# A change to a kernel

A Trainium2 kernel in raw Bass. Each change is traced through the code before it is run; then its result is given, and at the end why.

## The inputs

From the reference program:

~~~python
D_MODEL = 1024
BATCH = 1
SEQ = 256
DEPTH = 4
CHUNK = 64
N_MIXERS = 3
A_HEADS = 16
A_HEAD_DIM = D_MODEL // A_HEADS
A_LEFT_CHUNKS = 8
A_BAND = (A_LEFT_CHUNKS + 1) * CHUNK
A_REL_CLIP = 128
B_HEADS = 4
B_KEY_DIM = D_MODEL // 2
B_VAL_DIM = D_MODEL
B_HK = B_KEY_DIM // B_HEADS
B_HV = B_VAL_DIM // B_HEADS
B_GATE_RANK = 16
B_GATE_TAU = 16.0
C_HEADS = 8
C_HEAD_DIM = D_MODEL // (2 * C_HEADS)
C_Q_BLOCK = 128
T5_BUCKETS = 32
T5_MAX_DIST = 128
FFN_HIDDEN = ((8 * D_MODEL + 3 * 256 - 1) // (3 * 256)) * 256
DN_ALPHA = (2.0 * DEPTH) ** 0.25
DN_BETA = (8.0 * DEPTH) ** -0.25
N_A = (DEPTH + 2) // 3
N_B = (DEPTH + 1) // 3
N_C = DEPTH // 3
LN_EPS = 1e-5
RMS_EPS = 1e-6
DEPTH_2 = 1
N_MEM = 256
A_HEADS_2 = 8
A_HEAD_DIM_2 = 64
A_WIDTH = A_HEADS_2 * A_HEAD_DIM_2
IDX_HEADS = 8
IDX_DIM = 64
TOPK_MAX = 256
Q_BLOCK = 128
CONV_WIDTH = 512
CONV_K = 3
X_HEADS = 4
X_HEAD_DIM = D_MODEL // X_HEADS
D_FF = 2816
ROPE_THETA = 10000.0
EPS = 1e-6
_drawn_inputs = setup_inputs
def setup_inputs(seed=0):
    out = dict(first_inputs(seed))
    for name, value in second_inputs(seed + 1).items():
        if name != "x":
            out[name + "_2"] = value
    return out
def setup_inputs(seed=0):
    import zlib
    import numpy as np
    out = dict(_drawn_inputs(seed))
    spreads = {}
    factors = {'a_rel_bias': 4.552,
     'b_b_g': 3.72,
     'b_g_norm': 6.476,
     'c_lam_q2': 3.849,
     'c_lam_k2': 2.903,
     'c_g_norm': 7.308,
     'ffn2_pre_g_2': 2.928,
     'ffn2_post_g_2': 4.27}
    for name, (base, spread) in spreads.items():
        noise = np.random.default_rng([zlib.crc32(name.encode()), seed]).standard_normal(out[name].shape)
        drawn = base * np.exp(spread * noise) if base else spread * noise
        out[name] = __import__('jax').numpy.asarray(drawn.astype(out[name].dtype))
    for name, factor in factors.items():
        out[name] = (out[name] * factor).astype(out[name].dtype)
    return out
~~~

## The kernel

This version passes the check below. Parts that the changes do not touch are left out, as marked.

~~~python
import math
from contextlib import ExitStack
import numpy as np
import concourse.bass as bass
from concourse import mybir
F32 = mybir.dt.float32
F32R = mybir.dt.float32r
ALU = mybir.AluOpType
ACT = mybir.ActivationFunctionType
AX = mybir.AxisListType
P = 128
D = 1024
S = 256
NB = S // P
KD = D // P
CH = 64
# ... lines 17 to 29 left out
A_H = 16
C_H = 8
# ... lines 32 to 38 left out
HEADS = (0, 2, 1, 3)
# ... lines 40 to 43 left out
    def next(self, *events):
        self.count += self.step
        for event in events:
            if self.counting:
                assert event not in self.value, event
                self.value[event] = self.count
            assert self.value[event] == self.count, event
        return self.sem, self.step
    def at(self, event):
        return self.sem, (self.value.get(event, 1) if self.counting else self.value[event])
# ... lines 54 to 66 left out
def build_program(nc, ins, out):
    with ExitStack() as ctx:
# ... lines 69 to 76 left out
        turned = signal("turned")
        w_hi_full = signal("w_hi_full")
        x_hi_full = signal("x_hi_full")
        act_step = signal("act_step")
        w_lo_full = signal("w_lo_full")
        x_lo_full = signal("x_lo_full")
        dve_step = signal("dve_step")
        pool_step = signal("pool_step")
# ... lines 85 to 104 left out
        ident = sbuf("ident", [P, P])
# ... lines 106 to 111 left out
        bank = [ctx.enter_context(nc.psum_tensor(f"bank{i}", [P, 1024], F32)) for i in range(4)]
        def half(i):
            return bank[i // 2][:, 512 * (i % 2):512 * (i % 2) + 512]
# ... lines 115 to 118 left out
        def units_cols(w, c0, n, rows=D):
            for c in range(n):
                unit(w, 0, rows, c0 + c * 256, 256)
        def units_rows(w, rows, c0=0):
# ... lines 123 to 134 left out
        for st in STAGES:
# ... lines 136 to 171 left out
        def parts(n):
            _, tiles, cols = units[n]
# ... lines 174 to 238 left out
        at = {}
        mem_scope = ExitStack()
        for st in STAGES:
# ... lines 242 to 269 left out
        for st in STAGES:
# ... lines 271 to 280 left out
        before = dict(zip(STAGES, ("in", *STAGES[:-1])))
# ... lines 282 to 297 left out
        def with_fills(jobs, start, fills):
            left = list(start)
            order = []
            for what, n in attention_order(jobs):
                if what == "fill":
                    order += [left.pop(0) for _ in range(min(fills(n, left), len(left)))]
# ... lines 304 to 308 left out
            8, [("F", i) for i in range(5, 16)] + out_plan, lambda n, left: {-2: 1, -1: 2}.get(n, 1))
        order_x = [("F", i) for i in range(4)] + with_fills(
            4, [("F", i) for i in range(4, 8)] + out_plan[:3], lambda n, left: 2 if left and left[0][0] == "F" else 1 if n >= 2 else 0)
        order_d = with_fills(4, [("F", i) for i in range(14, 28)], lambda n, left: {-2: 1, -1: 4}.get(n, 2))
        jobs_gb = [(g, b) for g in range(4) for b in range(NB)]
        jobs_bg = [(b, g) for b in range(NB) for g in range(2)]
        def tensor_program(e):
            emptied = [[] for _ in range(8)]
            split_seen = set()
            def clear(*banks):
                for k in banks:
                    for s, event in emptied[k]:
                        e.wait_ge(*s.at(event))
                    emptied[k] = []
            def take(u):
# ... lines 324 to 327 left out
            def half_F(u, m, x, k0, bk):
                w, (_, tiles, cols) = take(u), units[u]
                if m == 0:
                    clear(bk)
                ps = half(bk).rearrange("p (m n) -> p m n", n=S)
                for t in range(tiles):
                    for i, (wi, ai) in enumerate(PASSES):
                        mm = e.matmul(ps[:, m, :], w[wi][:, t, m * P:(m + 1) * P], x[ai][:, k0 + t, :],
                                      start=t == 0 and i == 0, stop=t == tiles - 1 and i == 2)
                if m == cols // P - 1:
                    mm.then_inc(*psum_full.next(("unit", u)))
            def rows(u, x, b, k0, psums, opens, closes, events, halves=(0, 1)):
                w, (_, tiles, cols) = take(u), units[u]
                for c in halves:
# ... lines 342 to 344 left out
                    for t in range(tiles):
                        for i, (ai, wi) in enumerate(PASSES):
                            mm = e.matmul(psums[c][:, 0:width], x[ai][:, k0 + t, b * P:(b + 1) * P], w[wi][:, t, 512 * c:512 * c + width],
                                          start=opens and t == 0 and i == 0, stop=closes and t == tiles - 1 and i == 2)
                if events:
                    mm.then_inc(*psum_full.next(*events))
            def turn(src, key, banks, tiles, ready):
                for q in range(0, tiles, 4):
                    n = min(4, tiles - q)
                    bk = banks[(q // 4) % len(banks)]
                    clear(bk)
                    for s, event in ready[min(q // 4, len(ready) - 1)]:
                        e.wait_ge(*s.at(event))
                    for j in range(n):
                        tr = e.transpose(half(bk)[:, j * P:(j + 1) * P], src[:, (q + j) * P:(q + j + 1) * P], ident[:, :])
                    tr.then_inc(*turned.next((key, q // 4)))
                    emptied[bk] = [(x_lo_full, (key, q // 4))]
# ... lines 362 to 371 left out
            def x_ready(st, *blocks):
                for b in blocks:
                    e.wait_ge(*x_lo_full.at(((before[st], b), 1)))
            def ext_products(*keys):
                for key in keys:
                    bk = ext_bank[key]
                    e.wait_ge(*tables_full[key].at(key))
                    clear(bk)
                    if key == "c":
                        mm = e.matmul(half(bk)[0:C_H, :], tab_c, sel_c, start=True, stop=True)
                    else:
                        for k, n in enumerate((P, P, 1)):
                            mm = e.matmul(half(bk)[0:A_H, :], tab_a[int(key[1])][0:n, k, :], sel_a[0:n, k, :], start=k == 0, stop=k == 2)
                    mm.then_inc(*psum_full.next(("ext", key)))
# ... lines 386 to 431 left out
            def ffn(st):
                f, u0 = at[st], first[st]
                for b in range(NB):
                    x_ready(st, b)
                    clear(2 * b, 2 * b + 1)
                    for k in range(4):
                        ps = half(2 * b + k % 2)[:, 256 * (k // 2):256 * (k // 2) + 256]
# ... lines 439 to 446 left out
                for c in range(2, FT):
                    r = c % 2
                    for k in range(2):
                        if c == 2 and k == 1:
                            for b in range(NB):
                                turn(f.hf[:, b, :], (st, "late", b), (4 + b,), 4, [[(dve_step, (st, "h", b))]])
                        for m in range(2):
                            half_F(u0 + 2 * c + k, m, xT, 0, 2 * k + r)
                    emptied[r] = [(act_step, (st, "silu", c))]
                    emptied[2 + r] = [(dve_step, (st, "h", c))]
                def ready(s, b):
                    if s < 2:
                        e.wait_ge(*x_lo_full.at(((st, "late", 1), 0)))
                    else:
                        e.wait_ge(*x_lo_full.at((st, "h", s)))
                close(st, f.hT, ready)
# ... lines 463 to 474 stand in the diff
                    pos = slice(64 * (HEADS[sl] % 2), 64 * (HEADS[sl] % 2) + 64)
                    for kb in range(b + 1):
                        mm = e.matmul(ps[pos, HEADS[sl] // 2, :], values_of(kb, HEADS[sl]), at[st].soft.pT[:, n % 2, kb, sl, :],
                                      start=kb == 0, stop=kb == b)
                mm.then_inc(*psum_full.next((st, "values", n)))
                emptied[6] = [(x_lo_full, (st, "o", n))]
            def mixer_ac(st):
                a, u0 = at[st], first[st]
                uo = closing[st][0]
                clear(0, 1, 2, 3)
                opening(st, xT, lambda b: x_ready(st, b), lambda: hand_on(before[st], 1), lambda c: act_step if c else dve_step)
# ... lines 486 to 493 stand in the diff
                    if what == "F":
                        half_F(u0 + 4 + n // 2, n % 2, xT, 0, (n // 2) % 4)
                        if n % 2:
                            emptied[(n // 2) % 4] = [(act_step, (st, "qk", n // 2))]
                    elif what == "score":
# ... lines 499 to 501 left out
                        clear(4, 5)
                        for sl in range(4):
# ... lines 504 to 507 left out
                            mm = e.matmul(half(4 + sl // 2)[:, 256 * (sl % 2):256 * (sl % 2) + nk],
                                          a.qT[pos, g % 2, h, b * P:(b + 1) * P], a.kT[pos, g % 2, h, 0:nk], start=True, stop=True)
                        mm.then_inc(*psum_full.next((st, "score", n)))
                        emptied[4] = emptied[5] = [(dve_step, (st, "minus max", n, 3))]
                    elif what == "turn":
                        turn_p(st, n, 2 if st == "c" else 4, jobs_gb[n][1] + 1)
                    elif what == "values":
                        g, b = jobs_gb[n]
                        if n == 0:
                            e.wait_ge(*dve_step.at((st, "v", 1, 0)))
# ... lines 518 to 532 stand in the diff
                            heads_to_rows(st, n, b, lambda kb, h, g=g: a.v[:, kb, 64 * (4 * g + h):64 * (4 * g + h) + 64])
                    elif what == "out":
                        s, b = n
                        out_ready(s, b)
                        if s == 0:
                            clear(2 * b, 2 * b + 1)
                        rows(uo + s, a.aT, b, 2 * s, acc[b], s == 0, False, [("unit", uo + s)] if b else [])
                close(st, a.aT, out_ready, [n for _, n in out_plan])
            def mixer_b():
# ... lines 542 to 545 left out
                emptied[0] = [(act_step, (st, "k", 0))]
# ... lines 547 to 550 left out
                for k in range(KD):
                    mm = e.matmul(half(4)[0:16, 0:S], m.g1[:, k, :], xf[:, k, :], start=k == 0, stop=k == KD - 1)
                mm.then_inc(*psum_full.next((st, "low")))
# ... lines 554 to 559 left out
                for h in range(4):
                    mm = e.matmul(bank[3][:, 256 * h:256 * h + 256], m.g2[:, h * P:(h + 1) * P], m.low[:, :], start=True, stop=True)
                mm.then_inc(*psum_full.next((st, "gate")))
# ... lines 563 to 575 left out
                for b in range(NB):
                    clear(4 + b)
                    for h in range(4):
                        tr = e.transpose(half(4 + b)[:, h * P:(h + 1) * P], m.kT[:, h, b * P:(b + 1) * P], ident[:, :])
                    tr.then_inc(*turned.next((st, "kd", b)))
                    emptied[4 + b] = [(act_step, (st, "kd", b))]
                def chunk_kv(n):
# ... lines 583 to 588 left out
                    for h in range(4):
                        mm = e.matmul(bank[2 + n % 2][:, 256 * h:256 * h + 256], m.kd[at_rows, b, h, :], m.v[at_rows, b, 256 * h:256 * h + 256],
                                      start=True, stop=True)
                    mm.then_inc(*psum_full.next((st, "kv", n)))
                    emptied[b0] = emptied[b0 + 1] = [(dve_step, (st, "state", n))]
                def readout(n):
# ... lines 595 to 600 left out
                    for h in range(4):
                        mm = e.matmul(bank[b][at_rows, 256 * h:256 * h + 256], m.qT[:, h, n * CH:(n + 1) * CH], m.state[:, n % 2, h, :],
                                      start=True, stop=True)
                    mm.then_inc(*psum_full.next((st, "read", n)))
# ... lines 605 to 620 left out
            def mixer_d():
# ... lines 622 to 632 left out
                def to_features(b):
                    e.wait_ge(*dve_step.at((st, "rope", b)))
                    for k, c0 in enumerate((0, 640)):
                        clear(4 + k)
                        for t in range(4):
                            tr = e.transpose(half(4 + k)[:, t * P:(t + 1) * P], m.rope[:, b, c0 + t * P:c0 + (t + 1) * P], ident[:, :])
# ... lines 639 to 653 left out
                for b in range(NB):
                    nk = P * (b + 1)
                    for g in range(2):
                        clear(4, 5)
                        for sl in range(4):
                            h = 4 * g + HEADS[sl]
                            pos = slice(64 * (h % 2), 64 * (h % 2) + 64)
                            mm = e.matmul(half(4 + sl // 2)[:, 256 * (sl % 2):256 * (sl % 2) + nk], m.qiT[pos, h // 2, b * P:(b + 1) * P], m.kiT[pos, 0:nk],
# ... lines 662 to 668 left out
                for what, n in order_d:
# ... lines 670 to 674 left out
                    if what == "score":
                        clear(4, 5)
                        for sl in range(4):
                            h = 4 * g + HEADS[sl]
                            pos = slice(64 * (h % 2), 64 * (h % 2) + 64)
                            mm = e.matmul(half(4 + sl // 2)[:, 256 * (sl % 2):256 * (sl % 2) + nk], m.qaT[pos, h // 2, b * P:(b + 1) * P], m.kaT[pos, 0:nk],
# ... lines 681 to 705 left out
            def mixer_x():
                st, m, u0 = "x", at["x"], first["x"]
                uo = closing[st][0]
                e.wait_ge(*x_lo_full.at((("mem", 1, 4), 0)))
# ... lines 710 to 716 left out
                for what, n in order_x:
# ... lines 718 to 722 left out
                    if what == "out":
                        s, b = n
                        e.wait_ge(*x_lo_full.at((st, "o", 2 * (s // 2) + b)))
# ... lines 726 to 730 left out
                    if what == "score":
                        e.wait_ge(*act_step.at((st, "q", 2 * g + 1)))
                        clear(4)
                        for q in range(2):
                            for k in range(2):
                                mm = e.matmul(half(4)[:, 256 * q:256 * q + 256], m.qT[:, 4 * g + 2 * q + k, b * P:(b + 1) * P], m.kT[:, 4 * g + 2 * q + k, :],
                                              start=k == 0, stop=k == 1)
                        mm.then_inc(*psum_full.next((st, "score", n)))
# ... lines 739 to 741 left out
                    elif what == "values":
# ... lines 743 to 745 left out
                        e.wait_ge(*act_step.at((st, "pT", n, 1)))
                        for q in range(2):
                            for d in range(2):
                                for kb in range(2):
                                    c0 = 256 * (2 * g + q) + d * P
                                    mm = e.matmul(half(5)[:, (2 * q + d) * P:(2 * q + d + 1) * P], m.v[:, kb, c0:c0 + P], m.soft.pT[:, n % 2, kb, q, :],
                                                  start=kb == 0, stop=kb == 1)
                        mm.then_inc(*psum_full.next((st, "values", n)))
                        emptied[5] = [(x_lo_full, (st, "o", n))]
                def ready(s, b):
                    e.wait_ge(*x_lo_full.at((st, "o", 2 * (s // 2) + b)))
# ... lines 757 to 770 left out
        def scalar_program(e):
            split = [0]
            def hi_to(n):
                while split[0] <= min(n, len(units) - 1):
                    u = split[0]
                    _, tiles, cols = units[u]
                    if u >= SPLIT_SLOTS:
                        e.wait_ge(*psum_full.at(("unit", u - SPLIT_SLOTS)))
                    e.wait_ge(*raw_full[u % RAW_SLOTS].at(u))
                    e.activation(w_hi[u % SPLIT_SLOTS][:, 0:tiles * cols], raw[u % RAW_SLOTS][:, 0:tiles * cols], ACT.Copy).then_inc(*w_hi_full.next(u))
                    split[0] += 1
            def turned_hi(dst, block, key, tiles, t0, banks, gain=None):
                for q in range(0, tiles, 4):
                    n = min(4, tiles - q)
                    ps = half(banks[(q // 4) % len(banks)])[:, 0:n * P].rearrange("p (t n) -> p t n", n=P)
                    hi = dst[0][:, t0 + q:t0 + q + n, block * P:(block + 1) * P]
                    e.wait_ge(*turned.at((key, q // 4)))
                    if gain is None:
                        e.activation(hi, ps, ACT.Copy).then_inc(*x_hi_full.next((key, q // 4)))
                    else:
                        for j in range(n):
                            a = e.activation(hi[:, j, :], ps[:, j, :], ACT.Copy, scale=gain[:, q + j:q + j + 1])
                        a.then_inc(*x_hi_full.next((key, q // 4)))
            def hand_on(st, b):
                if st == "in":
                    turned_hi(xT, b, ("in", b), KD, 0, (4 + 2 * b, 5 + 2 * b))
                else:
                    turned_hi(xT, b, (st, b), KD, 0, (4, 5), pre_gain[pre_norms[st]] if st in pre_norms else None)
            def gather(st, b, c):
                if st in post_norms:
# ... lines 801 to 804 left out
                    e.activation(work[:, b, 512 * c:512 * c + 512], half(base + 2 * b + c), ACT.Square,
                                 accum_out=stats[:, b, c:c + 1]).then_inc(*act_step.next((st, "squares", b, c)))
            def finish(st, b):
                if st in pre_norms:
                    e.wait_ge(*dve_step.at((st, "out", b, 1)))
                    e.activation(work[:, b, :], resid[:, b, :], ACT.Square, accum_out=stats[:, b, 0:1]).then_inc(*act_step.next((st, "pre squares", b)))
            def close(st, between=()):
                u0, total, _ = closing[st]
# ... lines 813 to 837 left out
            def ffn(st):
                f, u0 = at[st], first[st]
                def silu(c, bk, event):
# ... lines 841 to 843 left out
                    e.activation(f.sg[:, c % 2, :], half(bk), ACT.Silu).then_inc(*act_step.next((st, "silu", c)))
# ... lines 845 to 849 left out
                for c in range(2, FT):
                    hi_to(u0 + 2 * c + 4)
                    if c == 2:
                        for b in range(NB):
                            turned_hi(f.hT, b, (st, "late", b), 4, 0, (4 + b,))
# ... lines 855 to 860 left out
            def exps(st, n, slots, nk):
                soft, r = at[st].soft, n % 2
                for i in range(slots):
                    e.wait_ge(*dve_step.at((st, "minus max", n, i)))
                    a = e.activation(soft.p[:, r, i, 0:nk], soft.p[:, r, i, 0:nk], ACT.Exp, scale=-1.0, bias=soft.s[:, r, 4 + i:5 + i],
                                     accum_out=soft.s[:, r, 8 + i:9 + i])
                a.then_inc(*act_step.next((st, "exp", n)))
# ... lines 868 to 875 stand in the diff
                e.activation(dst, ps, ACT.Copy).then_inc(*x_hi_full.next((st, "o", n)))
            def mixer_ac(st):
                a, u0 = at[st], first[st]
                uo = closing[st][0]
# ... lines 880 to 882 left out
                    e.activation(a.v[:, b, 512:1024], acc[b][1], ACT.Copy).then_inc(*act_step.next((st, "v", b, 1)))
                opening_units(st, evacuate)
                if st == "c":
                    e.wait_ge(*dve_step.at((st, "lam sums")))
# ... lines 887 to 893 stand in the diff
                            c = n // 2
                            g = c // 2
                            dst = (a.qT, a.kT)[c % 2][:, g % 2, :, :]
                            ps = half(c % 4).rearrange("p (m n) -> p m n", n=S)
                            e.wait_ge(*psum_full.at(("unit", u0 + 4 + c)))
                            if c % 2 == 0:
                                for b in range(NB):
                                    ev = e.activation(reversed_block(dst[:, :, b * P:(b + 1) * P]), ps[:, :, b * P:(b + 1) * P], ACT.Copy)
                            else:
                                ev = e.activation(dst, ps, ACT.Copy)
# ... lines 904 to 906 left out
                    if what == "out":
                        if n[1] == 1:
                            hi_to(uo + n[0] + 4)
# ... lines 910 to 913 left out
                    elif what == "turn":
                        copy_pT(st, n, 2 if st == "c" else 4, b + 1, backwards=True)
                    elif what == "values":
                        if st == "c":
                            if n:
                                out_turned(n - 1)
                            e.wait_ge(*psum_full.at((st, "values", n)))
# ... lines 921 to 927 stand in the diff
                        else:
                            values_hi(st, n, a.aT[0][:, 2 * g:2 * g + 2, b * P:(b + 1) * P], half(6)[:, 0:2 * P].rearrange("p (t n) -> p t n", n=P))
                close(st)
            def mixer_b():
# ... lines 932 to 968 left out
                for b in range(NB):
                    e.wait_ge(*turned.at((st, "kd", b)))
                    e.activation(m.kd[:, b, :, :], half(4 + b).rearrange("p (h n) -> p h n", n=P), ACT.Copy).then_inc(*act_step.next((st, "kd", b)))
                q_out(1)
                for b in range(NB):
# ... lines 974 to 976 left out
                    for h in range(4):
                        sq = e.activation(w3[:, h, :], o[:, h, :], ACT.Square, accum_out=stats[:, b, h:h + 1])
                    sq.then_inc(*act_step.next((st, "squares", b)))
# ... lines 980 to 982 left out
            def mixer_d():
# ... lines 984 to 994 left out
                def step(i):
# ... lines 996 to 998 left out
                    ps = half(c % 4).rearrange("p (m n) -> p m n", n=S)
# ... lines 1000 to 1069 left out
                gain = pre_gain["mem_g_2"]
# ... lines 1071 to 1073 left out
            def mixer_x():
                st, m, u0 = "x", at["x"], first["x"]
                uo = closing[st][0]
# ... lines 1077 to 1124 left out
        def vector_program(e):
# ... lines 1126 to 1128 left out
            def lo_to(n):
                while split[0] <= min(n, len(units) - 1):
                    u = split[0]
                    _, tiles, cols = units[u]
                    size = tiles * cols
                    h, l = w_hi[u % SPLIT_SLOTS][:, 0:size], w_lo[u % SPLIT_SLOTS][:, 0:size]
                    e.wait_ge(*w_hi_full.at(u))
                    e.tensor_tensor(l, raw[u % RAW_SLOTS][:, 0:size], h.bitcast(F32), ALU.subtract).then_inc(*w_lo_full.next(u))
                    split[0] += 1
            def lower(lo, src, hi, event):
                e.wait_ge(*x_hi_full.at(event))
                e.tensor_tensor(lo, src, hi.bitcast(F32), ALU.subtract).then_inc(*x_lo_full.next(event))
            def turned_lo(dst, block, key, tiles, t0, banks, gain=None):
                for q in range(0, tiles, 4):
                    n = min(4, tiles - q)
                    ps = half(banks[(q // 4) % len(banks)])[:, 0:n * P].rearrange("p (t n) -> p t n", n=P)
                    hi = dst[0][:, t0 + q:t0 + q + n, block * P:(block + 1) * P]
                    lo = dst[1][:, t0 + q:t0 + q + n, block * P:(block + 1) * P]
                    if gain is None:
                        lower(lo, ps, hi, (key, q // 4))
                    else:
                        e.wait_ge(*x_hi_full.at((key, q // 4)))
                        for j in range(n):
                            d = e.scalar_tensor_tensor(lo[:, j, :], ps[:, j, :], gain[:, q + j:q + j + 1], hi[:, j, :].bitcast(F32),
                                                       op0=ALU.mult, op1=ALU.subtract)
                        d.then_inc(*x_lo_full.next((key, q // 4)))
            def hand_on(st, b):
                if st == "in":
                    turned_lo(xT, b, ("in", b), KD, 0, (4 + 2 * b, 5 + 2 * b))
                    if b:
                        ext_out("a0")
                else:
                    turned_lo(xT, b, (st, b), KD, 0, (4, 5), pre_gain[pre_norms[st]] if st in pre_norms else None)
            def ext_out(*keys):
                for key in keys:
                    e.wait_ge(*psum_full.at(("ext", key)))
                    e.tensor_scalar(ext[key], half(ext_bank[key])[0:ext[key].shape[0], :], ROOT, None, ALU.mult).then_inc(*dve_step.next(("ext", key)))
            def power_ready(col, factor, eps, event):
                e.tensor_scalar(col, col, factor, eps, ALU.mult, ALU.add).then_inc(*dve_step.next(event))
            def gather(st, b, c):
                if st in layer_norms:
# ... lines 1170 to 1173 left out
                    e.scalar_tensor_tensor(work[:, b, sl], resid[:, b, sl], ALPHA, half(closing[st][2] + 2 * b + c),
                                           op0=ALU.mult, op1=ALU.add).then_inc(*dve_step.next((st, "freed", b, c)))
                    own()
                    e.bn_stats(stats[:, b, 6 * c:6 * c + 6], work[:, b, sl]).then_inc(*dve_step.next())
            def pre_norm(st, b):
# ... lines 1179 to 1181 left out
                e.wait_ge(*pool_step.at((st, "pre rsqrt", b)))
                e.tensor_scalar(work[:, b, :], resid[:, b, :], s, None, ALU.mult).then_inc(*dve_step.next((st, "pre", b)))
            def finish(st, b):
                s, wk, row = stats[:, b, :], work[:, b, :], resid[:, b, :]
                if st in layer_norms:
# ... lines 1187 to 1192 left out
                    for c in range(2):
                        sl = slice(512 * c, 512 * c + 512)
                        e.scalar_tensor_tensor(wk[:, sl], wk[:, sl], s[:, 12:13], gain_g[:, sl], op0=ALU.subtract, op1=ALU.mult).then_inc(*dve_step.next((st, "centred", b, c)))
                    e.wait_ge(*pool_step.at((st, "rsqrt", b)))
                    if b == 0:
                        e.wait_ge(*gain_b_full.at(st))
                    for c in range(2):
# ... lines 1200 to 1202 left out
                        e.scalar_tensor_tensor(row[:, sl], wk[:, sl], s[:, 13:14], gain_b[:, sl], op0=ALU.mult, op1=ALU.add).then_inc(*dve_step.next(*names))
                else:
# ... lines 1205 to 1209 left out
                    e.wait_ge(*pool_step.at((st, "rsqrt", b)))
                    if b == 0:
                        e.wait_ge(*gain_g_full.at(st))
                    for c in range(2):
                        sl = slice(512 * c, 512 * c + 512)
                        e.scalar_tensor_tensor(wk[:, sl], half(closing[st][2] + 2 * b + c), s[:, 2:3], gain_g[:, sl],
                                               op0=ALU.mult, op1=ALU.mult).then_inc(*dve_step.next((st, "freed", b, c)))
# ... lines 1217 to 1220 left out
            def close(st, between=()):
                u0, total, _ = closing[st]
# ... lines 1223 to 1247 left out
            def ffn(st):
                f, u0 = at[st], first[st]
                def gated(c, bk, event):
                    e.wait_ge(*psum_full.at(event))
                    e.wait_ge(*act_step.at((st, "silu", c)))
                    e.tensor_tensor(f.hf[:, c % 2, :], half(bk), f.sg[:, c % 2, :], ALU.mult).then_inc(*dve_step.next((st, "h", c)))
# ... lines 1254 to 1268 left out
            def logits(st, n, slots, nk, scores, added, root):
                soft, r = at[st].soft, n % 2
                for i in range(slots):
                    d = e.tensor_tensor_reduce(soft.p[:, r, i, 0:nk], scores(i), added(i), -1.0 / root, LARGE, ALU.add, ALU.min,
                                               accum_out=soft.s[:, r, 4 + i:5 + i])
                    d.then_inc(*dve_step.next((st, "minus max", n, i)))
            def reciprocals(st, n, slots):
                s = at[st].soft.s[:, n % 2, :]
                e.wait_ge(*act_step.at((st, "exp", n)))
                e.reciprocal(s[:, 12:12 + slots], s[:, 8:8 + slots]).then_inc(*dve_step.next())
                own()
            def normalise(st, n, slots, nk):
                soft, r = at[st].soft, n % 2
# ... lines 1282 to 1287 left out
            def mixer_ac(st):
                a, u0 = at[st], first[st]
                uo = closing[st][0]
# ... lines 1291 to 1297 left out
                if st == "c":
                    e.wait_ge(*lam_full.at("all"))
                    e.tensor_tensor(a.lam4[:, 0:3:2, :], a.lam4[:, 0:3:2, :], a.lam4[:, 1:4:2, :], ALU.mult).then_inc(*dve_step.next())
                    own()
                    e.reduce_sum(a.lam[:, 0:2], a.lam4[:, 0:3:2, :], AX.X).then_inc(*dve_step.next((st, "lam sums")))
                    e.wait_ge(*act_step.at((st, "lam")))
                    e.tensor_tensor(a.lam[:, 4:5], a.lam[:, 2:3], a.lam[:, 3:4], ALU.subtract).then_inc(*dve_step.next())
                    own()
# ... lines 1306 to 1320 stand in the diff
                    if what == "score":
                        if n == 0:
                            e.wait_ge(*pool_step.at((st, "bias")))
                        e.wait_ge(*psum_full.at((st, "score", n)))
                        heads = [2 * g + i % 2 if st == "c" else 4 * g + i for i in range(4)]
                        logits(st, n, 4, nk, lambda i: bank[2][:, 256 * i:256 * i + nk], lambda i: a.bias[:, heads[i], b * P:b * P + nk], ROOT)
                    elif what == "finish":
# ... lines 1328 to 1330 left out
                        p, s = a.soft.p[:, r], a.soft.s[:, r, :]
                        reciprocals(st, n, 4)
                        e.tensor_scalar(s[:, 14:16], s[:, 14:16], a.lam[:, 5:6], None, ALU.mult).then_inc(*dve_step.next())
                        own()
                        for q in range(2):
                            e.tensor_scalar(p[:, 2 + q, 0:nk], p[:, 2 + q, 0:nk], s[:, 14 + q:15 + q], None, ALU.mult).then_inc(*dve_step.next())
# ... lines 1337 to 1342 stand in the diff
                                out_turned(n - 1)
                            s = a.cst[:, r, :]
# ... lines 1345 to 1355 stand in the diff
                            sl, cols = slice(2 * g, 2 * g + 2), slice(b * P, (b + 1) * P)
                            values_lo(st, n, a.aT[0][:, sl, cols], a.aT[1][:, sl, cols], half(6)[:, 0:2 * P].rearrange("p (t n) -> p t n", n=P))
                close(st)
            def mixer_b():
# ... lines 1360 to 1363 left out
                e.wait_ge(*x_lo_full.at(((before[st], 1), 1)))
                e.tensor_tensor(xf, xT[0][:, :, :].bitcast(F32), xT[1][:, :, :].bitcast(F32), ALU.add).then_inc(*dve_step.next((st, "xf")))
                lo_to(u0 + 8)
# ... lines 1367 to 1374 left out
                e.scalar_tensor_tensor(m.t1[:, :, :], m.z[:, :, :], -1.0, m.z[:, :, :], op0=ALU.mult, op1=ALU.max).then_inc(*dve_step.next((st, "abs")))
# ... lines 1376 to 1378 left out
                e.tensor_scalar(m.la[:, :, :], m.la[:, :, :], 1.0 / 16.0, None, ALU.mult).then_inc(*dve_step.next())
                own()
                e.wait_ge(*pool_step.at((st, "keep")))
# ... lines 1382 to 1386 left out
                e.tensor_tensor(m.kT[:, :, :], m.kT[:, :, :], m.t1[:, :, :], ALU.mult).then_inc(*dve_step.next((st, "k_dec")))
                lo_to(u0 + 14)
                def states(n):
# ... lines 1390 to 1395 left out
                    for h in range(4):
                        src, dst, old = kv[:, 256 * h:256 * h + 256], m.state[:, n % 2, h, :], m.state[:, (n + 1) % 2, h, :]
# ... lines 1398 to 1404 left out
                def norm_block(b):
# ... lines 1406 to 1410 left out
                    e.wait_ge(*pool_step.at((st, "o rsqrt", b)))
# ... lines 1412 to 1415 left out
                    for c in range(2):
                        sl = slice(512 * c, 512 * c + 512)
                        e.tensor_tensor(wk[:, sl], wk[:, sl], m.rs[:, b, sl], ALU.mult).then_inc(*dve_step.next((st, "normed", b, c)))
# ... lines 1419 to 1425 left out
                for b in range(NB):
                    turned_lo(xT, b, (st, "o", b), KD, 0, (4 + 2 * b, 5 + 2 * b))
                close(st)
            def mixer_d():
# ... lines 1430 to 1432 left out
                lo_to(u0 + 8)
                def step(i):
                    if i % 2 == 0:
                        return
                    c = i // 2
                    if c in (10, 11):
                        dst = m.gate_c[:, 2 * (c - 10):2 * (c - 10) + 2, 2:S + 2]
# ... lines 1440 to 1446 stand in the diff
                        e.wait_ge(*dsa_full.at("all"))
                    for c0, nh in ((0, 9), (640, 9)):
                        src = m.proj[:, b, c0:c0 + 64 * nh].rearrange("p (h a n) -> p h a n", a=2, n=32)
                        dst = m.rope[:, b, c0:c0 + 64 * nh].rearrange("p (h a n) -> p h a n", a=2, n=32)
# ... lines 1451 to 1453 left out
                        for k, op in ((0, ALU.subtract), (1, ALU.add)):
                            o = dst[:, :, k, :]
                            e.tensor_tensor(o, src[:, :, k, :], cb, ALU.mult)
                            e.tensor_tensor(tmp, src[:, :, 1 - k, :], sb, ALU.mult).then_inc(*dve_step.next())
                            own()
                            d = e.tensor_tensor(o, o, tmp, op)
                            d.then_inc(*dve_step.next(*([(st, "rope", b)] if c0 and k else [])))
                            own()
                def top_keys(b):
# ... lines 1463 to 1471 left out
                    e.tensor_scalar(m.mask[:, b, 0:nk], m.left[:, 0:nk], TAKEN, -MASKED, ALU.is_equal, ALU.mult).then_inc(*dve_step.next())
# ... lines 1473 to 1481 left out
                for b in range(NB):
# ... lines 1483 to 1485 left out
                    e.wait_ge(*pool_step.at(("mem rsqrt", b)))
                    e.tensor_scalar(mem[:, b, :], mem[:, b, :], col, None, ALU.mult).then_inc(*dve_step.next(("mem", b)))
# ... lines 1488 to 1522 left out
                e.wait_ge(*pool_step.at((st, "pad")))
                zc = m.qiT
                for k in range(4):
                    own()
                    e.tensor_scalar(zc[:, k, :], m.gate_c[:, k, 0:S], m.cw[:, k, 0:1], None, ALU.mult).then_inc(*dve_step.next())
                    for j in (1, 2):
                        own()
                        e.scalar_tensor_tensor(zc[:, k, :], m.gate_c[:, k, j:j + S], m.cw[:, k, j:j + 1], zc[:, k, :],
                                               op0=ALU.mult, op1=ALU.add).then_inc(*dve_step.next())
                own()
                e.wait_ge(*act_step.at((st, "F", 13)))
                e.tensor_tensor(zc[:, :, :], zc[:, :, :], m.gate_b[:, :, :], ALU.mult).then_inc(*dve_step.next((st, "conv")))
                lower(xT[1][:, 4:8, :], zc[:, :, :], xT[0][:, 4:8, :], (st, "conv"))
                for c in range(4):
                    dst = m.sig[:, 2 * c:2 * c + 2, :]
                    e.wait_ge(*psum_full.at(("unit", u0 + 19 + c)))
                    e.tensor_tensor(dst, dst, half(c).rearrange("p (m n) -> p m n", n=S), ALU.mult).then_inc(*dve_step.next((st, "ya", c)))
                    lo_to(u0 + 23 + c)
                for c in range(4):
                    dst = m.sigb[:, 2 * c:2 * c + 2, :]
                    e.wait_ge(*psum_full.at(("unit", u0 + 23 + c)))
                    e.tensor_tensor(dst, dst, half(c).rearrange("p (m n) -> p m n", n=S), ALU.mult).then_inc(*dve_step.next((st, "yb", c)))
                    own()
                    e.tensor_tensor(dst, dst, m.sig[:, 2 * c:2 * c + 2, :], ALU.add).then_inc(*dve_step.next((st, "y", c)))
                    if c != 2:
# ... lines 1548 to 1551 left out
                        d.then_inc(*x_lo_full.next((st, "merged", min(c, 2))))
                    lo_to(u0 + 27 + c)
                gain = pre_gain["mem_g_2"]
                def mem_turned(b, t0):
                    turned_lo(at["x"].mT, b, ("mem", b, t0), 4, t0, (2 * b + t0 // 4,), gain[:, t0:t0 + 4])
                close(st, [lambda b=b, t0=t0: mem_turned(b, t0) for b in range(NB) for t0 in (0, 4)])
            def mixer_x():
                st, m, u0 = "x", at["x"], first["x"]
                uo = closing[st][0]
                lo_to(u0 + 7)
                hand_on("d", 1)
                def evacuate(b):
                    e.wait_ge(*psum_full.at((st, "open", b)))
                    for c in range(2):
                        e.tensor_copy(m.v[:, b, 512 * c:512 * c + 512], acc[b][c]).then_inc(*dve_step.next((st, "v", b, c)))
                opening_units(st, evacuate)
# ... lines 1568 to 1578 stand in the diff
                    if what == "score":
                        if n == 0:
                            e.wait_ge(*pool_step.at((st, "none")))
                        e.wait_ge(*psum_full.at((st, "score", n)))
# ... lines 1583 to 1590 left out
            lo_to(3)
# ... lines 1592 to 1604 left out
        def pool_program(e):
            def rsqrt(col, mean, event):
                e.wait_ge(*dve_step.at(mean))
                e.tensor_tensor(col, col, minus_half[:, 0:col.shape[1]], ALU.pow).then_inc(*pool_step.next(event))
# ... lines 1609 to 1613 left out
            def ext_store(*keys):
                for key in keys:
                    e.wait_ge(*dve_step.at(("ext", key)))
                    e.dma_start(ext_dram[key], ext[key]).then_inc(*ext_full[key].next(key))
            def mask_bias(st):
                for b in range(NB):
                    c0 = b * P + P * (b + 1) - CH
                    e.wait_ge(*bias_full.at(st))
                    e.wait_ge(*pool_step.last())
                    ms = e.memset(at[st].bias[P - CH:P, :, c0:c0 + CH], MASKED)
                    ms.then_inc(*pool_step.next(*([(st, "bias")] * b)))
            e.memset(minus_half[:, :], -0.5).then_inc(*pool_step.next("half"))
            e.wait_ge(*pool_step.at("half"))
            for st in STAGES:
# ... lines 1628 to 1634 left out
                if st == "b":
                    keep = at[st].keep
                    e.wait_ge(*psum_full.at((before[st], "acc", 1, 1)))
                    e.wait_ge(*pool_step.last())
                    e.memset(keep[:, :], 1.0).then_inc(*pool_step.next())
                    e.wait_ge(*pool_step.last())
                    e.memset(keep[:, :].rearrange("p (n c) -> p n c", c=CH)[:, :, 0:1], 0.0).then_inc(*pool_step.next((st, "keep")))
                    for b in range(NB):
                        rsqrt(stats[:, b, 0:4], (st, "o mean", b), (st, "o rsqrt", b))
                if st == "x":
                    e.wait_ge(*psum_full.at((before[st], "acc", 1, 1)))
                    e.wait_ge(*pool_step.last())
                    e.memset(at[st].none[:, :], 0.0).then_inc(*pool_step.next((st, "none")))
                if st == "d":
# ... lines 1649 to 1651 left out
                    e.wait_ge(*pool_step.last())
# ... lines 1653 to 1657 left out
        def sync_program(e):
            loaded = [0]
            def loads_to(n):
                while loaded[0] <= min(n, len(units) - 1):
                    u = loaded[0]
                    src, tiles, cols = units[u]
# ... lines 1664 to 1683 left out
            def bias(st):
                key = st
# ... lines 1686 to 1738 left out
        block = ctx.enter_context(nc.Block())
# ... lines 1740 to 1781 left out
~~~

## The check

Each version is built for the chip and then run in the instruction-level simulator with its race detector on. The run must end, and the outputs must be finite and agree with the reference within bounds. A version can fail by a data race, a semaphore race, a deadlock, NaN or inf, wrong values, a read of memory that it has not written, or a refusal by the build. The simulator fills memory that was never written with NaN and refuses most reads of bytes that still belong to an earlier tile. The race detector takes semaphore waits and drains, with what follows from them, as order. Queue order serves between TensorE's matmuls and transposes, except in the row-tile case below; on another engine it does not order a compute instruction's write after an earlier compute instruction's read, whatever the distance. It also counts as data races, when nothing orders them, two engines on one PSUM bank and 32-partition quadrant, reads included; two matmuls from different row tiles of one tiling mode into one bank and quadrant; and two Pool instructions in which different Q7 cores both read or both write the same 16 partitions, the cores being counted from each operand's start partition. A wait on an engine's compute instruction covers its earlier compute instructions. Most reads of SBUF or PSUM bytes last written under another tensor's name are refused, padding included.

## Change 1, to the kernel above

~~~diff
--- before.py
+++ after.py
@@ -463,12 +463,16 @@
             def turn_p(st, n, slots, blocks):
                 soft = at[st].soft
                 e.wait_ge(*dve_step.at((st, "p", n)))
+                one = st == "c"
                 for kb in range(blocks):
-                    clear(6 + kb)
+                    bk, c0 = (6, 2 * P * kb) if one else (6 + kb, 0)
+                    if kb == 0 or not one:
+                        clear(bk)
                     for i in range(slots):
-                        tr = e.transpose(half(6 + kb)[:, i * P:(i + 1) * P], soft.p[:, n % 2, i, kb * P:(kb + 1) * P], ident[:, :])
-                    tr.then_inc(*turned.next((st, "p", n, kb)))
-                    emptied[6 + kb] = [(act_step, (st, "pT", n, kb))]
+                        tr = e.transpose(half(bk)[:, c0 + i * P:c0 + (i + 1) * P], soft.p[:, n % 2, i, kb * P:(kb + 1) * P], ident[:, :])
+                    if kb == blocks - 1 or not one:
+                        tr.then_inc(*turned.next((st, "p", n, kb)))
+                    emptied[bk] = [(act_step, (st, "pT", n, kb))]
             def heads_to_rows(st, n, b, values_of):
                 ps = half(6)[:, 0:2 * P].rearrange("p (t n) -> p t n", n=P)
                 for sl in range(4):
@@ -486,8 +490,8 @@
                 if st == "a0":
                     ext_products("a1", "c")
                 def out_turn(n):
-                    turn(a.o[:, n % 2, :], (st, "o", n), (7,), 2, [[(dve_step, (st, "o", n))]])
-                    emptied[7] = [(x_lo_full, ((st, "o", n), 0))]
+                    turn(a.o[:, n % 2, :], (st, "o", n), (6,), 2, [[(dve_step, (st, "o", n))]])
+                    emptied[6] = [(x_lo_full, ((st, "o", n), 0))]
                 def out_ready(s, b):
                     e.wait_ge(*x_lo_full.at(((st, "o", 2 * s + b), 0) if st == "c" else (st, "o", 2 * s + b)))
                 for what, n in order_qk:
@@ -518,15 +522,15 @@
                             e.wait_ge(*act_step.at((st, "v", 1, 1)))
                         if st == "c" and n:
                             out_turn(n - 1)
-                        clear(6)
+                        clear(7 if st == "c" else 6)
                         e.wait_ge(*act_step.at((st, "pT", n, b)))
                         if st == "c":
                             for q in range(2):
                                 for kb in range(b + 1):
-                                    mm = e.matmul(half(6)[:, q * P:(q + 1) * P], a.soft.pT[:, n % 2, kb, q, :],
+                                    mm = e.matmul(half(7)[:, q * P:(q + 1) * P], a.soft.pT[:, n % 2, kb, q, :],
                                                   a.v[:, kb, (2 * g + q) * P:(2 * g + q + 1) * P], start=kb == 0, stop=kb == b)
                             mm.then_inc(*psum_full.next((st, "values", n)))
-                            emptied[6] = [(dve_step, (st, "o", n))]
+                            emptied[7] = [(dve_step, (st, "o", n))]
                             if n == 7:
                                 out_turn(7)
                         else:
@@ -868,8 +872,10 @@
             def copy_pT(st, n, slots, blocks, backwards=False):
                 for kb in range(blocks):
                     dst = at[st].soft.pT[:, n % 2, kb, 0:slots, :]
-                    ps = half(6 + kb)[:, 0:slots * P].rearrange("p (i n) -> p i n", n=P)
-                    e.wait_ge(*turned.at((st, "p", n, kb)))
+                    one = st == "c"
+                    ps = half(6)[:, 2 * P * kb:2 * P * kb + slots * P] if one else half(6 + kb)[:, 0:slots * P]
+                    ps = ps.rearrange("p (i n) -> p i n", n=P)
+                    e.wait_ge(*turned.at((st, "p", n, blocks - 1 if one else kb)))
                     e.activation(reversed_block(dst) if backwards else dst, ps, ACT.Copy).then_inc(*act_step.next((st, "pT", n, kb)))
             def values_hi(st, n, dst, ps):
                 e.wait_ge(*psum_full.at((st, "values", n)))
@@ -887,7 +893,7 @@
                     e.activation(a.lam[:, 2:4], a.lam[:, 0:2], ACT.Exp).then_inc(*act_step.next((st, "lam")))
                 def out_turned(n):
                     g, b = jobs_gb[n]
-                    turned_hi(a.aT, b, (st, "o", n), 2, 2 * g, (7,))
+                    turned_hi(a.aT, b, (st, "o", n), 2, 2 * g, (6,))
                 for what, n in order_qk:
                     if what == "F":
                         if n % 2:
@@ -921,7 +927,7 @@
                             for q in range(2):
                                 if q or n:
                                     e.wait_ge(*act_step.last())
-                                sq = e.activation(a.square[:, :], half(6)[:, q * P:(q + 1) * P], ACT.Square, accum_out=a.cst[:, n % 2, q:q + 1])
+                                sq = e.activation(a.square[:, :], half(7)[:, q * P:(q + 1) * P], ACT.Square, accum_out=a.cst[:, n % 2, q:q + 1])
                                 sq.then_inc(*act_step.next((st, "squares", n, q)))
                             if n == 7:
                                 out_turned(7)
@@ -1306,15 +1312,21 @@
                     e.tensor_scalar(a.lam[:, 5:6], a.lam[:, 4:5], LAMBDA_INIT, -1.0, ALU.add, ALU.mult).then_inc(*dve_step.next())
                 def out_turned(n):
                     g, b = jobs_gb[n]
-                    turned_lo(a.aT, b, (st, "o", n), 2, 2 * g, (7,))
+                    turned_lo(a.aT, b, (st, "o", n), 2, 2 * g, (6,))
+                def outputs(n):
+                    e.wait_ge(*pool_step.at((st, "o rsqrt", n)))
+                    for q in range(2):
+                        d = e.scalar_tensor_tensor(a.o[:, n % 2, q * P:(q + 1) * P], half(7)[:, q * P:(q + 1) * P], a.cst[:, n % 2, q:q + 1],
+                                                   a.gn[:, :], op0=ALU.mult, op1=ALU.mult)
+                    d.then_inc(*dve_step.next((st, "o", n)))
                 for what, n in order_qk:
                     if what == "F":
                         if n % 2:
-                            lo_to(u0 + 4 + n // 2 + 4)
+                            lo_to(u0 + 4 + n // 2 + 3)
                         continue
                     if what == "out":
                         if n[1] == 1:
-                            lo_to(uo + n[0] + 4)
+                            lo_to(uo + n[0] + 3)
                         continue
                     g, b = jobs_gb[n]
                     r, nk = n % 2, P * (b + 1)
@@ -1337,6 +1349,8 @@
                             own()
                             d = e.scalar_tensor_tensor(p[:, q, 0:nk], p[:, q, 0:nk], s[:, 12 + q:13 + q], p[:, 2 + q, 0:nk], op0=ALU.mult, op1=ALU.add)
                             d.then_inc(*dve_step.next(*([(st, "p", n)] if q else [])))
+                        if n >= 2:
+                            outputs(n - 2)
                     elif what == "values":
                         if st == "c":
                             if n:
@@ -1345,11 +1359,8 @@
                             k = (1.0 - LAMBDA_INIT) ** -2
                             e.wait_ge(*act_step.at((st, "squares", n, 1)))
                             power_ready(s, k / P, RMS_EPS * k, (st, "o mean", n))
-                            e.wait_ge(*pool_step.at((st, "o rsqrt", n)))
-                            for q in range(2):
-                                d = e.scalar_tensor_tensor(a.o[:, r, q * P:(q + 1) * P], half(6)[:, q * P:(q + 1) * P], s[:, q:q + 1], a.gn[:, :],
-                                                           op0=ALU.mult, op1=ALU.mult)
-                            d.then_inc(*dve_step.next((st, "o", n)))
+                            if n >= 6:
+                                outputs(n)
                             if n == 7:
                                 out_turned(7)
                         else:
@@ -1440,7 +1451,7 @@
                         e.wait_ge(*act_step.at((st, "F", c - 2)))
                         e.wait_ge(*psum_full.at(("unit", u0 + 5 + c)))
                         e.tensor_tensor(dst, dst, half(c % 4).rearrange("p (m n) -> p m n", n=S), ALU.mult).then_inc(*dve_step.next((st, "F", c)))
-                    lo_to(u0 + 9 + c)
+                    lo_to(u0 + 8 + c)
                 def rope(b):
                     e.wait_ge(*act_step.at((st, "rest", b)))
                     if b == 0:
@@ -1568,11 +1579,11 @@
                 for what, n in order_x:
                     if what == "F":
                         if n % 2:
-                            lo_to(u0 + 12 + n // 2)
+                            lo_to(u0 + 11 + n // 2)
                         continue
                     if what == "out":
                         if n[1] == 1:
-                            lo_to(uo + n[0] + 4)
+                            lo_to(uo + n[0] + 3)
                         continue
                     g, b = jobs_gb[n]
                     r = n % 2
~~~

### Trace

1. Hunks in order.
 - `turn_p`: stage c puts both key blocks in bank 6 at columns `2 * P * kb`, with one `turned` increment at the last block.
 - tensor `out_turn`: bank 7 becomes 6.
 - tensor `values`: stage c products move from bank 6 to 7, and `emptied[7]` gets `(st, "o", n)`.
 - `copy_pT`: new source slice and wait key.
 - scalar `out_turned`: bank 6. Scalar squares: bank 7.
 - vector: `out_turned` on bank 6; new `outputs(n)`; `lo_to` offsets from +4 to +3 in `mixer_ac`.
 - vector `finish`: `outputs(n - 2)` for n >= 2. Vector `values`: `outputs(n)` only for n >= 6.
 - `mixer_d`, `mixer_x`: `lo_to` one unit less ahead.

2. Bank 6 extents. Stage c has `slots` = 2. For b=0 the transposes fill columns 0..255; for b=1, kb=1 gives c0=256 and columns 256..511. That is one 2 KiB bank exactly. The slots are disjoint fp32 transposes that accumulate nothing, so one landing beside another loses no data. `copy_pT` reads `2 * P * kb` up to +256, the same columns, and the rearrange gives [p, 2, 128] as before.

3. Does the scalar engine read bank 6 while TensorE still writes the second block? For blocks=2 the only event is `(st, "p", n, 1)`, and the copy of kb=0 also waits on `blocks - 1` = 1. For blocks=1 both are 0. The increment sits on the last transpose, and the Trainium skill's TensorE page has matmuls complete in program order, so all blocks have landed. No printed line of stage c asks for the dropped event `(st, "p", n, 0)` when b=1.

4. Reuse of bank 6. `turn_p` leaves `emptied[6] = pT(n, last)`, since the loop's last pass sets it. `out_turn(n-1)` goes through `turn`, whose `clear(bk)` waits on that, then on `(st, "o", n-1)`. Afterwards `emptied[6]` is `x_lo ((o, n-1), 0)`, and the next `turn_p` clears it at kb=0. The x_lo increment follows vector's read, which followed x_hi, so scalar's read is finished too. ScalarE and VectorE never meet in the bank: `lower` waits on `x_hi_full`, and the next `copy_pT` waits on `turned`, after the clear.

5. Bank 7. `values` n clears it on `(dve_step, (st, "o", n-1))`. That increment is on the q=1 read in `outputs(n-1)`; a wait on it covers q=0. Vector reached `outputs(n-1)` after waiting `squares (n-1, 1)`, so both scalar reads are over. The PSUM page's bank rule is met: TensorE, ScalarE and VectorE have it in turn. On entry, `clear(7)` still collects whatever earlier users left in `emptied[7]`; after the stage, `emptied[7]` is `(o, 7)`, and bank 6 has x_lo of `(o, 7)`.

6. Does delaying `outputs` close a cycle? The body of `attention_order` is left out. One constraint is visible: `logits` for n writes `soft.p[:, n % 2]` after only `psum_full (score n)`, with no printed wait on `turned` of n-2. For that to be ordered, TensorE must issue turn n-2 before score n. The fill keys -2 and -1 suggest two scores ahead. So an iteration looks like turn n, score n+2, ..., values n. The place of `finish` is not fixed by printed lines.

7. If `finish` n+1 stands before `values` n: vector `values` 1 calls `out_turned(0)`, needing `outputs(0)`, done in `finish` 2, which comes first. `finish` 2 waits on exp 2, from score 2, issued by TensorE in iteration 0. `o rsqrt` 0 follows `o mean` 0 in vector `values` 0, before `finish` 2. TensorE's `values` 1 waits on o 0 likewise, and score 2 is already behind it. Middle trip n=4: TensorE waits on o 3, from `finish` 5, whose score 5 was issued in iteration 3.

8. Last trips: `finish` 7 gives o 5. `values` 6 does `out_turned(5)`, then `outputs(6)`. `values` 7 does `out_turned(6)`, mean, `outputs(7)`, `out_turned(7)`. Every o event appears once, in ascending order. If instead `finish` n+1 came after `values` n, vector would stall at `values` 1. The deciding line is left out; a software pipeline two scores deep and the switch at n >= 6 both fit the first order, since with the second o 6 would precede o 5.

9. `a.o` reuse. `outputs(n)` overwrites `a.o[:, n % 2]`, read by transposes of o(n-2). Vector's `out_turned(n-2)` in `values` n-1 waits on x_hi, which follows `turned` of those transposes. For n <= 5, `outputs(n)` is in `finish` n+2, later than `values` n-1. For n=6, 7, `values` 5 and 6 precede. The earlier write of the slot is behind the same chain.

10. `a.cst` reuse. Squares n accumulates into `cst[:, n % 2]`, still needed by `outputs(n-2)`. ScalarE waits on `psum_full (values n)`, and TensorE issued those after waiting on o(n-1), a later vector event than o(n-2). Closed for scalar writes. `outputs` waits on `(st, "o rsqrt", n)`, so pool's power result is complete, and `power_ready` for n writes a slot whose old reads are behind that chain.

11. Does `outputs` in `finish` run in other stages? It follows lines using `a.lam` and slots 12 to 15 at the same indentation. Lines 1328 to 1330 are left out, but multiplying by `a.lam[:, 5:6]` is stage c work only, and it sits at the same level. The operands are one PSUM tensor, a [P,1] scalar and an SBUF tensor, as in the removed block.

12. `lo_to` in `mixer_ac`. F pair c uses unit u0+4+c and calls `lo_to(u0+7+c)`. Unit u0+4+c was reached three pairs before. The last pair, c=7, leaves u0+14. If the closing units start at u0+12, that is uo+2; out (0,1) then reaches uo+3, and out s needs only uo+s. Splitting less far ahead adds no forward wait. `mixer_x`: F pair 3 reaches u0+14, the same shape.

13. `mixer_d`: pair c uses u0+5+c and reaches u0+8+c. At c=11 the wait on unit u0+16 needs w_lo up to 16, while c=10 gave u0+18. After c=13 the lead is u0+21. The `ya` loop waits on unit u0+19, covered, then calls `lo_to(u0+23)`; c=1 waits on 20, covered. Of the printed waits between, `F` 13 and `pad` need no unit beyond 18. How sync's raw loads interleave is left out.

14. "out" fills wait on x_lo of `(o, 2s+b)`, produced in vector `values` one job later, the same list position as before. With `finish` ahead of it, no fill waits on something later than previously.

15. Weighing. Bank extents, the single turn signal, bank handovers, `a.o` and `a.cst` reuse all close. The riskiest new access is the late read of bank 7 in `outputs`, closed by `emptied[7] = [(dve_step, (st, "o", n))]`. The residual risk is a deadlock at `values` 1 if `finish` n+1 follows `values` n in the hidden order, with a smaller one in hidden load order. The forecast is a pass.

Verdict before the run: it passes the check (chance of passing: 80 in 100).

### Result

The version passed the check. It also gave the right result on a Trainium2 chip.

## Why change 1 passed

A near version failed with a data race:

~~~text
PsumBankConflict: PSUM bank conflict (core 0): PE WRITE(bank3) and the earlier Activation READ(bank3) both use PSUM bank 6, partitions 0-31, and nothing orders them: the earlier instruction is Activation instruction #317 and engine PE is only synchronized with Activation instructions through #311.
Prior Instruction I-15431 : ACT Activation wait:S[act_step]>=82 out=[dt.float32@c_square_set:[[128, 128], [1, 128]], dt.float32@c_stats_set+1:[[4, 128], [1, 1]]] in=[dt.float32@bank3_set+384:[[1024, 128], [1, 128]], 0, 1, 0] func=ActivationFunctionType.Square  update:S[act_step]++1
[cut]
~~~

From that version to this one (the hunks that bear on the fault; 5 others are left out):

~~~diff
--- before.py
+++ after.py
@@ -314,5 +314,5 @@
         jobs_bg = [(b, g) for b in range(NB) for g in range(2)]
         def tensor_program(e):
-            emptied = [[] for _ in range(10)]
+            emptied = [[] for _ in range(8)]
             split_seen = set()
             def clear(*banks):
@@ -464,10 +464,14 @@
                 soft = at[st].soft
                 e.wait_ge(*dve_step.at((st, "p", n)))
+                one = st == "c"
                 for kb in range(blocks):
-                    clear(6 + kb)
+                    bk, c0 = (6, 2 * P * kb) if one else (6 + kb, 0)
+                    if kb == 0 or not one:
+                        clear(bk)
                     for i in range(slots):
-                        tr = e.transpose(half(6 + kb)[:, i * P:(i + 1) * P], soft.p[:, n % 2, i, kb * P:(kb + 1) * P], ident[:, :])
-                    tr.then_inc(*turned.next((st, "p", n, kb)))
-                    emptied[6 + kb] = [(act_step, (st, "pT", n, kb))]
+                        tr = e.transpose(half(bk)[:, c0 + i * P:c0 + (i + 1) * P], soft.p[:, n % 2, i, kb * P:(kb + 1) * P], ident[:, :])
+                    if kb == blocks - 1 or not one:
+                        tr.then_inc(*turned.next((st, "p", n, kb)))
+                    emptied[bk] = [(act_step, (st, "pT", n, kb))]
             def heads_to_rows(st, n, b, values_of):
                 ps = half(6)[:, 0:2 * P].rearrange("p (t n) -> p t n", n=P)
@@ -523,13 +523,13 @@
                         if st == "c" and n:
                             out_turn(n - 1)
-                        clear(8 if st == "c" else 6)
+                        clear(7 if st == "c" else 6)
                         e.wait_ge(*act_step.at((st, "pT", n, b)))
                         if st == "c":
                             for q in range(2):
                                 for kb in range(b + 1):
-                                    mm = e.matmul(half(6)[:, 2 * P + q * P:3 * P + q * P], a.soft.pT[:, n % 2, kb, q, :],
+                                    mm = e.matmul(half(7)[:, q * P:(q + 1) * P], a.soft.pT[:, n % 2, kb, q, :],
                                                   a.v[:, kb, (2 * g + q) * P:(2 * g + q + 1) * P], start=kb == 0, stop=kb == b)
                             mm.then_inc(*psum_full.next((st, "values", n)))
-                            emptied[8] = [(dve_step, (st, "o", n))]
+                            emptied[7] = [(dve_step, (st, "o", n))]
                             if n == 7:
                                 out_turn(7)
@@ -926,5 +928,5 @@
                                 if q or n:
                                     e.wait_ge(*act_step.last())
-                                sq = e.activation(a.square[:, :], half(6)[:, 2 * P + q * P:3 * P + q * P], ACT.Square, accum_out=a.cst[:, n % 2, q:q + 1])
+                                sq = e.activation(a.square[:, :], half(7)[:, q * P:(q + 1) * P], ACT.Square, accum_out=a.cst[:, n % 2, q:q + 1])
                                 sq.then_inc(*act_step.next((st, "squares", n, q)))
                             if n == 7:
@@ -1311,9 +1313,9 @@
                 def out_turned(n):
                     g, b = jobs_gb[n]
-                    turned_lo(a.aT, b, (st, "o", n), 2, 2 * g, (7,), at_col=2 * P)
+                    turned_lo(a.aT, b, (st, "o", n), 2, 2 * g, (6,))
                 def outputs(n):
                     e.wait_ge(*pool_step.at((st, "o rsqrt", n)))
                     for q in range(2):
-                        d = e.scalar_tensor_tensor(a.o[:, n % 2, q * P:(q + 1) * P], half(6)[:, 2 * P + q * P:3 * P + q * P], a.cst[:, n % 2, q:q + 1],
+                        d = e.scalar_tensor_tensor(a.o[:, n % 2, q * P:(q + 1) * P], half(7)[:, q * P:(q + 1) * P], a.cst[:, n % 2, q:q + 1],
                                                    a.gn[:, :], op0=ALU.mult, op1=ALU.mult)
                     d.then_inc(*dve_step.next((st, "o", n)))
~~~

The risky place is stage c's sharing of banks 6 and 7. In the near version, the values matmuls wrote `half(6)[:, 2 * P + q * P:3 * P + q * P]` and tracked that half under the invented key 8. `turn_p` wrote columns from 0 of the same bank after `clear(6 + kb)`, which waited only on `(act_step, (st, "pT", n, kb))`. The message names an Activation Square reading `bank3_set+384`, columns 384 to 511 of bank 6, with PE synchronized only through #311 and the read at #317. The PE write is likely the next job's transpose for kb=0, since the values matmuls did wait on `(st, "o", n)`.

Here all the values and their readers (`ACT.Square`, `outputs`) sit in bank 7, guarded by `emptied[7] = [(dve_step, (st, "o", n))]`. That event comes after both squares: vector waits `squares` (n, 1), pool's rsqrt waits `o mean`, and `outputs` waits `o rsqrt`. Bank 6 takes only the transposes; each user clears the real key 6, ending in `emptied[6] = [(x_lo_full, ((st, "o", n), 0))]`.

The deciding rule is that two engines in one bank and quadrant need order even at disjoint columns. The check and the message go by bank and quadrant alone, and the Trainium skill's PSUM page says outright that disjoint columns of one bank still collide.

The trace in hindsight. The forecast was right. Step 5 decided it, with step 4 for bank 6: the near version recorded `(st, "o", n)` too, but under key 8, which the `clear(6 + kb)` in `turn_p` never consulted, while here every writer of bank 6 or 7 in stage c clears that bank's own key. Recounted: o 0 to 5 come from `finish` 2 to 7 and o 6, 7 from `values`; the `lo_to` reaches u0+14, u0+18 and u0+21 hold. Steps 6 to 8 rested on the left-out body of `attention_order`, and steps 12 to 14 partly on left-out closing and load lines. The pass settles the deadlock doubt at `values` 1 and the doubt about load order for this program; the simulator and the chip run both ended with right results.

To carry over. When PSUM uses are moved between or packed into banks, keep one release record per physical bank, and check that every new writer waits on the last reader of any column in it, not just of its own columns.
